# A change to a kernel

A Trainium2 kernel in Tile. Each change is traced through the code before it is run; then its result is given, and at the end why.

## The inputs

From the reference program:

~~~python
D_MODEL = 1024
BATCH = 1
SEQ = 512
DEPTH = 1
CHUNK = 64
Q_BLOCK = 128
EPS = 1e-6
MLA_HEADS = 8
MLA_NOPE = 64
MLA_ROPE = 32
MLA_V = 64
MLA_Q_RANK = 384
MLA_KV_RANK = 256
ROPE_BASE = 10000.0
MLA_WIDTH = MLA_HEADS * MLA_V
DSA_HEADS = 8
DSA_HEAD_DIM = 64
DSA_WIDTH = DSA_HEADS * DSA_HEAD_DIM
IDX_HEADS = 8
IDX_DIM = 32
TOPK_MAX = 256
REL_BUCKETS = 32
REL_MAX_DIST = 128
IN_SPLITS = (MLA_Q_RANK, MLA_KV_RANK, MLA_ROPE, MLA_WIDTH,
             DSA_WIDTH, DSA_WIDTH, DSA_WIDTH, DSA_WIDTH,
             IDX_HEADS * IDX_DIM, IDX_DIM, IDX_HEADS,
             D_MODEL, D_MODEL)
IN_TOTAL = sum(IN_SPLITS)
kernel_name = 'hybrid_mla_dsa_gated_parallel'
_drawn_inputs = setup_inputs
def setup_inputs(seed: int = 0) -> dict:
    key = jax.random.key(seed)
    ks = jax.random.split(key, 13)
    def dense(k, shape):
        return jax.random.normal(k, shape, jnp.float32) * shape[-2] ** -0.5
    def gain(k, shape):
        return 1.0 + 0.05 * jax.random.normal(k, shape, jnp.float32)
    return {
        'x': jax.random.normal(ks[0], (BATCH, SEQ, D_MODEL), jnp.float32),
        'norm_g': gain(ks[1], (DEPTH, D_MODEL)),
        'w_in': dense(ks[2], (DEPTH, D_MODEL, IN_TOTAL)),
        'g_q_lat': gain(ks[3], (DEPTH, MLA_Q_RANK)),
        'w_uq': dense(ks[4], (DEPTH, MLA_Q_RANK, MLA_HEADS * (MLA_NOPE + MLA_ROPE))),
        'g_kv_lat': gain(ks[5], (DEPTH, MLA_KV_RANK)),
        'w_ukv': dense(ks[6], (DEPTH, MLA_KV_RANK, MLA_HEADS * (MLA_NOPE + MLA_V))),
        'w_o_a': dense(ks[7], (DEPTH, MLA_WIDTH, D_MODEL)),
        'w_o_b': dense(ks[8], (DEPTH, DSA_WIDTH, D_MODEL)),
        'w_out': dense(ks[9], (DEPTH, D_MODEL, D_MODEL)),
        'rel_bias': 0.5 * jax.random.normal(ks[10], (REL_BUCKETS, DSA_HEADS), jnp.float32),
        'final_g': gain(ks[11], (D_MODEL,)),
    }
def setup_inputs(seed=0):
    import zlib
    import numpy as np
    out = dict(_drawn_inputs(seed))
    spreads = {}
    factors = {'norm_g': 4.559, 'g_q_lat': 8.0, 'g_kv_lat': 8.0, 'rel_bias': 3.131}
    for name, (base, spread) in spreads.items():
        noise = np.random.default_rng([zlib.crc32(name.encode()), seed]).standard_normal(out[name].shape)
        drawn = base * np.exp(spread * noise) if base else spread * noise
        out[name] = __import__('jax').numpy.asarray(drawn.astype(out[name].dtype))
    for name, factor in factors.items():
        out[name] = (out[name] * factor).astype(out[name].dtype)
    return out
~~~

## The kernel

This version passes the check below. Parts that the changes do not touch are left out, as marked.

~~~python
import math
import random
from contextlib import ExitStack
import numpy as np
import concourse.bass as bass
import concourse.tile as tile
from concourse import mybir
from concourse._compat import with_exitstack
F32 = mybir.dt.float32
F32R = mybir.dt.float32r
BF16 = mybir.dt.bfloat16
AF = mybir.ActivationFunctionType
ALU = mybir.AluOpType
AX = mybir.AxisListType
ET = mybir.EngineType
P = 128
S = 512
D = 1024
NK = D // P
NT = S // P
# ... lines 21 to 25 left out
EPS = 1e-6
# ... lines 27 to 30 left out
FILL = -3.0e38
# ... lines 32 to 45 left out
        self.buf, self.ap = buf, ap
# ... lines 47 to 59 left out
class Step:
    abias = 0.0
    late = 0.0
    moves = 0.0
    pair = False
    pbias = None
    def __init__(self, options, outs, ins):
        self.options, self.outs, self.ins = options, outs, ins
    def then(self, more):
        (eng, t, emit), = self.options
        self.options = [(eng, t, lambda: (emit(), more()))]
        return self
# ... lines 72 to 74 left out
class Until:
    def __init__(self, cond):
        self.cond = cond
# ... lines 78 to 93 left out
def put(*bufs):
    for b in bufs:
        b.home.used[b.cls] -= 1
        b.home.free.append(b)
class Thread:
    def __init__(self, gen, prio, nudge):
        self.gen, self.prio, self.nudge, self.req, self.alive = gen, prio, nudge, None, True
class Flow:
    @staticmethod
    def lat(src, dst):
# ... lines 104 to 107 left out
        return {"PE": 0.2, "ACT": 0.15, "DVE": 0.16, "POOL": 0.08}[src]
    def __init__(self):
        self.free = {"PE": 0.6, "ACT": 0.6, "DVE": 0.6, "POOL": 0.6, "SP": 0.6}
# ... lines 111 to 115 left out
    def spawn(self, gen, prio):
        t = Thread(gen, prio, self.draw.random() * NUDGE)
        self.threads.append(t)
        self.advance(t, None)
        return t
# ... lines 121 to 146 left out
    def shares(step, eng):
        return step.pair if eng == "DVE" else eng == "POOL" and bool(step.ins) and not step.moves
    def run(self, stop=None):
        while self.threads:
# ... lines 151 to 153 left out
            for t in sorted(self.threads, key=lambda t: t.prio):
# ... lines 155 to 165 left out
            for t in self.threads:
                if isinstance(t.req, Step):
                    for i, (eng, dur, emit) in enumerate(t.req.options):
                        s = self.start(t.req, eng)
                        key = ((self.settled(t.req, eng, s) if eng in SETTLE and s < math.inf else s) + BIAS * t.prio + t.nudge, t.prio)
                        if len(t.req.options) > 1:
                            fin = s + dur + {"POOL": self.pbias if t.req.pbias is None else t.req.pbias, "ACT": t.req.abias}.get(eng, 0.0)
                            cand = (fin, s, eng, dur, emit, key)
                        else:
                            cand = (0.0, s, eng, dur, emit, key)
# ... lines 176 to 181 left out
            t, (_, s, eng, dur, emit, _) = best
            emit()
# ... lines 184 to 206 left out
RAW_LAG = {"DVE": 0.125, "POOL": 0.1, "ACT": 0.1}
# ... lines 208 to 210 left out
PSQUARE = -50
SETTLE = {'PE': {'DVE': 2.0, 'ACT': 2.0, 'POOL': 2.0, 'SP': 1.0}, 'SP': {'DVE': 1.0, 'ACT': 1.0, 'POOL': 1.0}}
TC_ARGS = {}
@with_exitstack
def tile_block(ctx: ExitStack, tc: tile.TileContext, a: dict, out: bass.AP, bias_dram: bass.AP):
# ... lines 216 to 219 left out
    run, spawn = flow.run, flow.spawn
    ctx.enter_context(tc.manual_schedule(engines={ET.PE, ET.DVE, ET.Activation, ET.Pool, ET.SP}))
    def fixed(name, shape, dt=F32):
        return Buf(const.tile(shape, dt, name=name), name)
    slots = ctx.enter_context(tc.tile_pool(name="slots", bufs=1, reuse_waits="tile"))
    rounded = {"w", "wo", "xg", "h", "qs", "th", "lat", "op", "qpe", "ph", "vv", "ys", "mg", "oh", "hs"}
    uid = [0]
    def fresh(b, cls):
        uid[0] += 1
        return slots.tile([P, S], F32R if cls in rounded else F32, tag=b.name, name=f"{b.name}_{cls}{uid[0]}", bufs=1)
# ... lines 230 to 232 left out
    QHI = Pool_([fixed(f"qhi{i}", [P, S], F32R) for i in range(4)])
# ... lines 234 to 236 left out
    def in_ps(v):
        return id(v.buf) in ps_bufs
    def slot(cls, cap=None):
        return Get(SB, cls, cap)
    def bank(cls):
        return Get(PS, cls, {"mm": 3, "lg": 2, "pt": 2, "pv": 1, "e": 6}.get(cls))
    def sc(x):
        return x.ap if isinstance(x, View) else x
    def bufs(*vs):
        return [v.buf for v in vs if isinstance(v, View)]
    def act_opt(dst, src, func=AF.Copy, scale=None, bias=None, accum=None):
        t = (0.05 if in_ps(src) else 0.1) + 0.00083 * src.n + ((0.18 if in_ps(src) else 0.09) if accum is not None else 0) + (0.09 if isinstance(scale, View) else 0)
        def emit():
            if func == AF.Copy and scale is None:
                nc.scalar.copy(dst.ap, src.ap)
            else:
                kw = {}
                if scale is not None:
                    kw["scale"] = sc(scale)
                if bias is not None:
                    kw["bias"] = sc(bias)
                if accum is not None:
                    kw["accum_out"] = sc(accum)
                nc.scalar.activation(dst.ap, src.ap, func, **kw)
        return ("ACT", t, emit)
    def act(dst, src, func=AF.Copy, scale=None, bias=None, accum=None):
        step = Step([act_opt(dst, src, func, scale, bias, accum)], bufs(dst, accum), bufs(src, scale, bias))
        step.count = 2 if accum is not None else 1
        return step
    def soon(step):
        step.pbias = 0.0
        return step
    def tt(dst, x, y, op, engs=("DVE",)):
        opts = []
        for e in engs:
            if e == "DVE":
                opts.append(("DVE", 0.07 + 0.00104 * x.n, lambda: nc.vector.tensor_tensor(dst.ap, x.ap, y.ap, op=op)))
            else:
                opts.append(("POOL", 0.15 + 0.0021 * x.n, lambda: nc.gpsimd.tensor_tensor(dst.ap, x.ap, y.ap, op=op)))
        step = Step(opts, bufs(dst), bufs(x, y))
        step.pair = not (in_ps(x) or in_ps(y))
        return step
    BOTH = ("DVE", "POOL")
    def stt(dst, x, s, y, op0, op1):
        step = Step([("DVE", (0.13 if isinstance(s, View) else 0.07) + 0.00104 * x.n,
                      lambda: nc.vector.scalar_tensor_tensor(dst.ap, x.ap, sc(s), y.ap, op0=op0, op1=op1))],
                    bufs(dst), bufs(x, s, y))
        step.pair = not (in_ps(x) or in_ps(y))
        return step
    def ts(dst, x, s1, s2, op0, op1=None):
        t = 0.1 + (0.00104 if in_ps(x) else 0.00052) * x.n
        kw = {} if op1 is None else {"op1": op1}
        step = Step([("DVE", t, lambda: nc.vector.tensor_scalar(dst.ap, x.ap, sc(s1), s2, op0, **kw))],
                    bufs(dst), bufs(x, s1))
        step.pair = not in_ps(x) and x.n > 8
        return step
    def scale_by(dst, x, s, engs=BOTH):
        opts = []
        for e in engs:
            if e == "DVE":
                t = 0.1 + (0.00104 if in_ps(x) else 0.00052) * x.n
                opts.append((e, t, lambda: nc.vector.tensor_scalar(dst.ap, x.ap, s.ap, None, ALU.mult)))
            elif e == "POOL":
                opts.append((e, 0.25 + 0.00083 * x.n,
                             lambda: nc.gpsimd.tensor_scalar(dst.ap, x.ap, s.ap, 1.0, ALU.mult, ALU.mult)))
            else:
                opts.append(act_opt(dst, x, AF.Copy, s))
        step = Step(opts, bufs(dst), bufs(x, s))
        step.pair = not in_ps(x)
        return step
    def small_pow(dst, src, mul):
        yield Step([("POOL", 0.17, lambda: nc.gpsimd.tensor_scalar(dst.ap, src.ap, mul, EPS, ALU.mult, ALU.add))],
                   bufs(dst), bufs(src))
        yield power(dst)
    def power(dst):
        w = dst.n
        return Step([("POOL", 0.3 + 0.17 * w,
                      lambda: nc.gpsimd.tensor_tensor(dst.ap, dst.ap, neghalf.tile[:, :w], op=ALU.pow))],
                    bufs(dst), bufs(dst))
    def lo_part(lo, x, hi, engs=BOTH):
        return tt(lo, x, hi.f, ALU.subtract, ("DVE",) if in_ps(x) else engs)
    def split_scaled(hi, lo, x, c):
        yield act(hi, x, AF.Copy, scale=c)
        yield stt(lo, x, c, hi.f, ALU.mult, ALU.subtract)
    def pe(time, outs, ins, emit, count=1):
        step = Step([("PE", time, emit)], bufs(*outs), bufs(*ins))
        step.count = count
        return step
    def mm(ps, pairs, start, stop, more=False):
        def emit():
            for i, (l, r) in enumerate(pairs):
# ... lines 328 to 333 stand in the diff
        return pair[0][:, sl], pair[1][:, sl]
    def turn(parts):
# ... lines 336 to 342 stand in the diff
    def passed():
        for x in list(held):
            x[0] -= 1
            if not x[0]:
                held.remove(x)
                x[1]()
    def dma(dst, src):
        d, s = (v.ap if isinstance(v, View) else v for v in (dst, src))
# ... lines 351 to 353 left out
        return Step([("SP", n / 360000.0, lambda: (nc.sync.dma_start(d, s), passed()))], bufs(dst), bufs(src))
    def pool_dma(dst, src):
        s = src.ap if isinstance(src, View) else src
        step = Step([("POOL", 1.03, lambda: nc.gpsimd.dma_start(dst.ap, s))], bufs(dst), bufs(src))
        step.moves = 4.0 * dst.n * dst.ap.shape[0] / 360000
        yield step
    def act_dma(dst, src):
        step = Step([("ACT", 0.41, lambda: nc.scalar.dma_start(dst.ap, src))], bufs(dst), [])
        step.moves = 4.0 * dst.n * dst.ap.shape[0] / 360000
        return step
    def act_move(dst, src):
        d = dst.ap if isinstance(dst, View) else dst
        step = Step([("ACT", 0.3, lambda: nc.scalar.dma_start(d, src.ap))], bufs(dst), bufs(src))
        step.moves = 4.0 * src.n * src.ap.shape[0] / 360000
        return step
    def backward(v):
        a = v.ap
        (row, col) = a.ap
        return View(v.buf, bass.AP(a.tensor, a.offset + (col[1] - 1) * col[0], [row, [-col[0], col[1]]]))
    def pool_dma_out(dst, src):
        step = Step([("POOL", 1.03, lambda: nc.gpsimd.dma_start(dst, src.ap))], [], bufs(src))
        step.moves = 4.0 * src.n * src.ap.shape[0] / 360000
        yield step
    def memset(eng, v, value):
        n = {"DVE": 0.01, "POOL": 0.03}[eng] + 0.0005 * v.n
        e = nc.vector if eng == "DVE" else nc.gpsimd
        return Step([(eng, n, lambda: e.memset(v.ap, value))], bufs(v), [])
    ident = fixed("ident", [P, P])
    normg = fixed("normg", [P, NK])
    glat = fixed("glat", [P, 5])
    ropec = fixed("ropec", [P, S])
    ropes = fixed("ropes", [P, S])
    neghalf = fixed("neghalf", [P, 8])
    widx = fixed("widx", [P, NT, 8])
    kpe = [fixed(f"kpe{c}", [68, S], F32R) for c in "hl"]
    mask = [fixed(f"mask{i}", [P, P * (i + 1)]) for i in range(NT)]
    junk = fixed("junk", [P, S])
# ... lines 391 to 396 left out
    TOK = [slice(t * P, (t + 1) * P) for t in range(NT)]
    LO, HI = slice(0, 256), slice(256, 512)
    SCORED = slice(P, S)
    PIECES = (slice(256, S), slice(P, 256), slice(0, P))
    SWAP = [(k + 16) % 32 for k in range(32)]
    done = set()
    def is_done(*keys):
        return Until(lambda: all(k in done for k in keys))
    def setup():
# ... lines 406 to 409 left out
        x0.append(Buf(x0[0].tile, "x0"))
        yield act_dma(x0[1].all.f[:, LO], a["xT"][0][:, LO])
        xt[0] = x0[0]
        yield memset("DVE", zeros.all, 0.0)
        yield memset("DVE", neghalf.all, -0.5)
        yield act(warm.all, neghalf.all, AF.Exp)
    def warm_up():
        ps = yield bank("pv")
# ... lines 418 to 426 left out
    def setup_pool():
        yield memset("POOL", mask[0].all, 0.0)
        yield memset("POOL", mask[0][0:64, 64:128], MASK)
# ... lines 430 to 441 left out
        done.add("rope")
    xt, eraw, xg, ewq, ewkv, eql, hT = {}, {}, {}, {}, {}, {}, {}
    def loads():
        for kp in range(4):
            for kk in range(2):
# ... lines 447 to 451 left out
                else:
                    yield dma(x.all.f[:, HI], a["xT"][0][:, HI])
                    x0.append(x)
                    yield dma(normg.all, a["norm_g"])
                if kp == 0:
# ... lines 457 to 460 left out
                    ck = slice(328 * kk, 328 * kk + 328)
# ... lines 462 to 472 left out
            if kp == XAT:
                yield dma(ident.all, a["ident"])
                yield dma(glat.all, a["g_lat"])
                spawn(x_squares(), PSQ)
                yield is_done("x loads")
        for kp in range(4):
            r = yield Get(RAW)
            yield dma(r[:, :768], a["w_ql"][kp])
            for c in range(2):
                eraw["ql", 2 * kp + c] = r[:, QR * c : QR * c + QR], c == 1
        done.add("loads")
    def square_sum(xn, dst):
        x = xn.all.f
        step = act(x, x, AF.Square, accum=dst.all)
        step.options.append(("DVE", 0.19 + 0.00104 * x.n, lambda: nc.vector.tensor_tensor_reduce(
            x.ap, x.ap, x.ap, op0=ALU.mult, op1=ALU.add, scale=1.0, scalar=0.0, accum_out=dst.tile)))
        step.pair = True
        return step
    def x_squares():
        tiles = []
        def squares():
# ... lines 494 to 500 left out
            for t in range(NT):
                yield tt(ss[:, t : t + 1], ss8[t, 0].all, ss8[t, 1].all, ALU.add)
            yield from small_pow(rstd.all, ss[:, :NT], 1.0 / D)
            put(ss)
            ps = yield bank("pv")
            yield turn([(ps[:, TOK[t]], View(rstd, rstd.tile[:, t : t + 1].to_broadcast([P, P]))) for t in range(NT)])
# ... lines 507 to 509 left out
            rbc.append(r)
        spawn(squares(), PSQ)
        for t in range(NT):
            for half in range(2):
                xn = yield slot("xn")
                yield dma(xn.all.f, a["x"][TOK[t], half * 512 : (half + 1) * 512])
                tiles.append(xn)
        done.add("x loads")
    rbc = []
    def split_w(raw, w, dst, key, cls="w", cap=None, release=False, early=False, cast=None):
        hi = yield slot(cls, cap)
        lo = yield slot(cls, cap)
        if dst is ewq and key == 0:
            yield Step([("DVE", 0.1 + 0.00052 * w, lambda: nc.vector.tensor_scalar(
                hi.tile[:, :w], raw.ap, 1.0, None, ALU.mult))], [hi], bufs(raw))
        else:
            yield act(hi[:, :w], raw)
        if cast is not None:
            cast.append(hi)
        step = lo_part(lo[:, :w], raw, hi[:, :w])
        yield soon(step) if early else step
        if release:
            put(raw.buf)
        dst[key] = (hi, lo)
    first_x, first_low, x0, first_kv = {}, set(), [], []
    def early_x():
        for k in range(NK):
# ... lines 537 to 539 left out
            if k == 0:
                for i, piece in enumerate(PIECES):
# ... lines 542 to 545 left out
                    yield act(part[0][:, piece], x, AF.Copy, scale=normg[:, 0:1])
                    first_x[i] = part
                    yield stt(part[1][:, piece], x, normg[:, 0:1], part[0][:, piece].f, ALU.mult, ALU.subtract)
# ... lines 549 to 554 left out
    def early_w():
        for k in range(NK):
            yield Until(lambda: ("q", k) in eraw)
            raw, last = eraw["q", k]
            yield from split_w(raw, 256, ewq, k, "w", WCAP, last, True)
            yield Until(lambda: ("kv", k) in eraw and len(first_x) == len(PIECES))
            raw, last = eraw["kv", k]
            yield from split_w(raw, 328, ewkv, k, "w", WCAP, last, True, first_kv)
        for k in range(NK):
            yield Until(lambda: ("ql", k) in eraw)
            raw, last = eraw["ql", k]
            yield from split_w(raw, QR, eql, k, "w", 2 * NK, last, True)
    def early_mm():
        qi_ps, kv_ps = [], []
        for _ in range(2):
            qi_ps.append((yield bank("e")))
        for _ in range(NT):
            kv_ps.append((yield bank("e")))
        yield Until(lambda: 0 in ewq)
        for i, piece in enumerate(PIECES[:2]):
            yield Until(lambda: i in first_x)
            for m in range(2):
                yield mm(qi_ps[m][:, piece], [(ewq[0][0][:, m * P : m * P + P], first_x[i][0][:, piece])], not i, False)
        for k in range(NK):
            if k == 0:
                yield Until(lambda: 1 in first_low)
                xk = cut(first_x[1], SCORED)
                w = [cut(ewq[k], slice(m * P, m * P + P)) for m in range(2)]
# ... lines 583 to 612 left out
        for half in range(2):
# ... lines 614 to 627 left out
        hi = yield slot("h")
        lo = yield slot("h")
# ... lines 630 to 742 left out
            yield Step([("DVE", t, lambda: nc.vector.max(m8.tile, work.tile))], [m8], [work])
            yield Step([("DVE", t, lambda: nc.vector.match_replace(work.tile, m8.tile, work.tile, MARK))], [work], [m8])
# ... lines 745 to 763 left out
        for tp, o, c0, c1 in ((toep, oh[0], 0, 320), (toep2, oh[1], 320, 640)):
# ... lines 765 to 775 left out
        def __init__(self, src, widths, body, cls="w", cap=None, prep=None):
# ... lines 777 to 848 left out
    def proj2(first, second):
        parts, raws = {}, []
# ... lines 851 to 880 left out
        def times(n, ps, more=False):
# ... lines 882 to 904 left out
        def take(key, step, release=None):
# ... lines 906 to 911 left out
        def add(dst, ps, y):
            step = tt(dst, part(ps), y, ALU.add)
            return step.then(lambda: [passed_by.pop()() for _ in list(passed_by)])
# ... lines 915 to 943 left out
    def values2():
        parts, raws = {}, []
# ... lines 946 to 948 left out
        def split_t(n, x, release=None):
# ... lines 950 to 983 left out
        def times(n, ps, more=False):
            for k in range(4):
                yield Until(lambda: n in parts and (k, 0) in hs and (k, 1) in hs)
                pair = parts[n][k // 2]
                w = cut(pair, slice(256 * (k % 2), 256 * (k % 2) + 256))
                x = side(n, k)
                for i in range(2):
                    yield mm3(ps[:, 256 * i : 256 * i + 256], cut(x, slice(i * P, i * P + P)), w, k == 0 and i == 0 and not more, k == 3 and i == 1, more)
                if k % 2:
                    put(*pair)
        def body(job):
            out = []
            for _ in range(4):
                out.append((yield slot("pair")))
# ... lines 998 to 1002 left out
        def take(half, out):
            v = yield Get(VV)
            for u in range(2):
# ... lines 1006 to 1010 left out
                if half == 1 and u == 0:
                    step.options = [(e, t, lambda emit=emit: passed_by.append(emit)) for e, t, emit in step.options]
# ... lines 1013 to 1016 left out
        left[0] += 1
# ... lines 1018 to 1022 left out
    def in_pairs(item):
        waiting.append(item)
# ... lines 1025 to 1027 left out
    left = [0]
    def hT_done():
        left[0] -= 1
        if left[0] == 0:
            for pair in hT.values():
                put(*pair)
            done.add("projections")
    sig = {}
    def gate(name, c, how=proj):
        def take(ps):
            if in_ps(ps.all):
                s = yield slot("sig")
                yield act(s.all.f, ps.all, AF.Tanh, scale=0.5)
                put(ps)
            else:
                s = ps
                yield act(s.all.f, s.all.f, AF.Tanh, scale=0.5)
            if c in away and name == "w_ga":
                yield act_move(spilt(c), s.all.f)
                put(s)
                done.add(("spilt", c))
# ... lines 1049 to 1052 left out
    def spilt(c):
        return bass.AP(bias_dram.tensor, NH * NREL + c * P * S, [[S, P], [1, S]])
    def fetch_gates():
        yield is_done("projections")
        for c in away:
            yield is_done(("spilt", c))
# ... lines 1059 to 1062 left out
    def silu2(name, c, how=proj):
        def take(ps):
            z = yield slot("z")
            yield act(z.all.f, ps.all, AF.Tanh, scale=0.5)
            yield stt(z.all.f, z.all.f, 1.0, ps.all, ALU.add, ALU.mult)
# ... lines 1068 to 1071 left out
    def values(br, half):
# ... lines 1073 to 1075 left out
        def take(u):
            if u == 0:
                v = yield Get(VV)
                tile_of.append(v)
# ... lines 1080 to 1087 left out
            ready.append(u)
# ... lines 1089 to 1092 left out
        def body(chunk):
            def run(job):
                yield Until(lambda: 0 in job.parts and (br == "a" or len(hT) == NK))
                if chunk == 0:
                    for _ in range(2):
                        banks.append((yield bank("mm")))
                per = nk // chunks
                for k in range(per * chunk, per * chunk + per):
                    part, o = divmod(k - per * chunk, 2)
                    yield Until(lambda: part in job.parts and (br == "b" or 3 + k in lat))
                    x = lat[3 + k] if br == "a" else hT[k]
                    w = cut(job.parts[part], slice(256 * o, 256 * o + 256))
                    for t in range(NT):
                        c = slice(256 * (t % 2), 256 * (t % 2) + 256)
                        yield mm3(banks[t // 2][:, c], cut(x, TOK[t]), w, k == 0 and t % 2 == 0, k == nk - 1 and t % 2 == 1)
                    if o == 1:
                        put(*job.parts[part])
# ... lines 1110 to 1120 left out
        else:
            left[0] += 1
# ... lines 1123 to 1132 left out
    def qpe_job():
        lat_users[0] += 1
        def take(ps, m):
            qr = yield slot("tmp", TCAP)
            yield from rope(qr.all.f, ps.all, slice(0, P))
# ... lines 1138 to 1143 left out
        def body(job):
            for m in range(2):
                ps = yield bank("mm")
                for k in range(3):
                    yield Until(lambda: m in job.parts and k in lat)
                    yield mm3(ps.all, cut(job.parts[m], slice(k * P, (k + 1) * P)), whole(lat[k]), k == 0, k == 2)
                put(*job.parts[m])
# ... lines 1151 to 1153 left out
    def mla_job(j):
        lat_users[0] += 1
        def take(ps, kind):
# ... lines 1157 to 1162 left out
            for part, t in enumerate((hi, lo)):
# ... lines 1164 to 1168 left out
                second.append(s)
# ... lines 1170 to 1174 left out
            yield is_done("rope", "kpe") if kind else Until(lambda: (2 * j + 1) // 4 in qpe)
            for b, pair in enumerate((first, second)):
                h = 2 * j + b
                pr = slice(32 * (h % 4), 32 * (h % 4) + 32)
# ... lines 1179 to 1187 left out
        def body(job):
            for kind in (0, 1):
                ps = yield bank("mm")
                n = 2 if kind else 3
                for k in range(n):
                    yield Until(lambda: kind in job.parts and 3 * kind + k in lat)
                    yield mm3(ps.all, cut(job.parts[kind], slice(k * P, (k + 1) * P)), whole(lat[3 * kind + k]), k == 0, k == n - 1)
                if not kind:
                    put(*job.parts[0])
                spawn(take(ps, kind), 7)
            put(*job.parts[1])
# ... lines 1199 to 1202 left out
    def attend(br, h, probs, ready, prio):
        y = (ya if br == "a" else yb)
        j, b = divmod(h, 2)
        turned = {}
        def turn_tile(kt, hi, lo):
            rows = range(kt, NT) if kt < 2 else (2, 3)
            yield Until(lambda: all(i in ready for i in rows))
            tp = yield bank("pt")
            if kt < 2:
                yield turn([(tp[:, TOK[i]], probs[i][:, TOK[kt]]) for i in rows])
            else:
                yield turn([(tp[:, P : 2 * P], probs[3][:, TOK[3]])] + [(tp[:, TOK[i]], probs[i][:, TOK[2]]) for i in rows])
            n0 = 0 if kt == 0 else P
            yield act(hi[:, n0:], tp[:, n0:])
            yield lo_part(lo[:, n0:], tp[:, n0:], hi[:, n0:])
            put(tp)
            turned[kt] = (hi, lo)
        lock = yield Get(LOCK)
        for kt in range(3):
            hi = yield slot("ph", PHCAP)
            lo = yield slot("ph", PHCAP)
            spawn(turn_tile(kt, hi, lo), prio)
        put(lock)
        group = br, h // 4
# ... lines 1227 to 1238 stand in the diff
        own, oth = slice(64 * b, 64 * b + 64), slice(64 - 64 * b, 128 - 64 * b)
        t = yield slot("tmp", TCAP)
        yield act(t.all.f[own, :], ps[oth, :])
        if j not in y:
            y[j] = yield slot("y")
        yield tt(y[j].all.f[own, :], ps[own, :], t.all.f[own, :], ALU.add)
        put(ps, t)
        done.add((br, h))
    class Sums:
        def __init__(self, group):
            self.group, self.have, self.done, self.left, self.buf = group, 0, False, len(group), None
        def at(self, i):
            if self.buf is None:
                self.buf = yield Get(SMALL)
            c = i - self.group[0]
            return self.buf[:, c : c + 1]
        def normalise(self, i, p, engs=None):
# ... lines 1256 to 1258 left out
            if i == self.group[0]:
                t = self.buf.tile
                yield Step([("DVE", 0.07, lambda: nc.vector.reciprocal(t[:, 4 : 4 + n], t[:, 0:n]))], [self.buf], [self.buf])
                self.done = True
            else:
                yield Until(lambda: self.done)
            c = 4 + i - self.group[0]
            step = scale_by(p, p, self.buf[:, c : c + 1], engs or NORM)
            step.abias = NORM_BIAS if engs else 0.0
            yield step
            self.left -= 1
            if not self.left:
                put(self.buf)
    def sums_of_head():
        return {i: s for s in (Sums(g) for g in GROUPS) for i in s.group}
    def prob_tiles(cls, cap):
        s = []
        for _ in range(3):
# ... lines 1277 to 1282 stand in the diff
        yield Until(lambda: ("a", h, 0) in operands and ("a", h, 1) in operands)
# ... lines 1284 to 1311 stand in the diff
        put(*slots)
    lanes = {"a": set(), "b": set()}
    def dsa_jobs(j, how=proj):
        def take_q(ps):
            yield Until(lambda: ("a", NH - 1, 0) in operands)
            q = yield Get(QHI)
            q2 = yield Get(QHI)
            lo = yield slot("op")
            yield from split_scaled(q.all, lo.all, ps.all, HD ** -0.5)
            put(ps)
            first, second = slice(0, 64), slice(64, 128)
# ... lines 1323 to 1328 left out
        def take_k(ps):
            first, second = slice(0, 64), slice(64, 128)
# ... lines 1331 to 1336 left out
            for part in (hi, lo):
                k = yield slot("op")
                for rows in (first, second):
                    yield dma(k[rows, :].f, part[first, :].f)
                yield dma(part[first, :].f, part[second, :].f)
                pairs.append(k)
# ... lines 1343 to 1347 left out
    def dsa_base(h):
        yield is_done("bias", *(("mask", i) for i in range(1, NT)))
        yield Until(lambda: h < 2 or ("b", h - 2) in done)
        bias = yield slot("bias")
        step = dma(bias.all.f, bass.AP(bias_dram.tensor, h * NREL + 1, [[1, P], [1, S]]))
        step.late = 1.5
        yield step
        slots, probs = yield from prob_tiles("p", 6)
        for i in range(NT):
            n = P * (i + 1)
            yield tt(probs[i], backward(bias.all.f[:, :n]), mask[i].all, ALU.add, BOTH)
        put(bias)
        bases[h] = (slots, probs)
    def dsa_head(h):
        j, b = divmod(h, 2)
        prio = PHEAD + 1 + 0.01 * h
        yield Until(lambda: ("b", h, 0) in operands and ("b", h, 1) in operands and h in bases)
# ... lines 1365 to 1390 stand in the diff
    def lane(br, head, b):
        for h in range(b, NH, 2):
            yield from head(h)
    ysplit = {}
    def y_gate(br, j):
        name = "w_za" if br == "a" else "w_zb"
        y = ya if br == "a" else yb
        yield Until(lambda: (br, 2 * j) in done and (br, 2 * j + 1) in done and (name, j) in zt)
        z = zt[name, j]
        yield tt(y[j].all.f, y[j].all.f, z.all.f, ALU.mult, BOTH)
        put(z)
        yield is_done("pairs")
        hi = yield slot("ys")
        lo = yield slot("ys")
# ... lines 1405 to 1409 left out
        hi = yield slot("mg")
        lo = yield slot("mg")
        yield act(hi[:, :n], x)
        yield soon(lo_part(lo[:, :n], x, hi[:, :n]))
        dst[key] = (hi, lo)
    def merged(m, s):
        x = s.all.f
        if m < 4:
            yield soon(tt(x[:, HI], x[:, LO], x[:, HI], ALU.subtract, BOTH))
            yield from split_m(x, S, left1, m)
# ... lines 1420 to 1422 left out
        yield from split_m(x, S, left2, m)
# ... lines 1424 to 1427 left out
        yield soon(tt(y[:, LO], x[:, HI], b[:, HI], ALU.subtract, BOTH))
        yield soon(tt(y[:, HI], y[:, LO], b[:, LO], ALU.add, BOTH))
        put(base[m])
        yield soon(tt(x[:, LO], x[:, LO], y[:, LO], ALU.subtract, BOTH))
        yield from split_m(y, S, left3, m)
# ... lines 1433 to 1438 left out
    def branch_out(br, m):
        def take(ps):
            s = sig["w_g" + br, m]
            yield stt(s.all.f, s.all.f, 1.0, ps.all, ALU.add, ALU.mult)
            put(ps)
            if br == "b":
                other = sig["w_ga", m]
                yield soon(tt(s.all.f, s.all.f, other.all.f, ALU.add, BOTH))
                put(other)
                yield from merged(m, s)
        def body(job):
            ps = yield bank("mm")
            for k in range(4):
                yield Until(lambda: 0 in job.parts and (br, k) in ysplit)
                yield mm3(ps.all, cut(job.parts[0], slice(k * P, (k + 1) * P)), whole(ysplit[br, k]), k == 0, k == 3)
            put(*job.parts[0])
# ... lines 1455 to 1468 left out
    def split_b(raw, key, last):
        hi = yield slot("wo", 32)
        lo = yield slot("wo", 32)
        yield act(hi.all, raw)
        yield soon(lo_part(lo.all, raw, hi.all))
        if last:
            put(raw.buf)
        right[key] = (hi, lo)
    def out_job(product, c):
        h, g = {1: (0, 0), 2: (0, 1), 3: (1, 1), 4: (0, 1), 6: (0, 0)}.get(product, (0, 0))
        def prep(job):
# ... lines 1480 to 1483 left out
            elif product in (5, 7):
                t = yield slot("wsum")
                yield soon(tt(t.all.f, raw[1], raw[0], ALU.subtract, BOTH))
# ... lines 1487 to 1490 left out
            else:
                for i in range(2):
                    yield Until(lambda: 2 * c + i in sums and (product == 6 or (6, 2 * c + i) in right))
                    t = sums[2 * c + i].all.f
                    yield soon(tt(t, raw[i], t, ALU.add if product == 6 else ALU.subtract, BOTH))
# ... lines 1496 to 1504 left out
        Job(src, [512, 512], None, prep=prep)
    xr, fg = {}, {}
    def final_loads():
        yield Until(lambda: 0 in left3)
        for t in range(NT):
            for half in range(2):
                x = yield slot("xr")
                yield dma(x.all.f, a["x"][TOK[t], half * 512 : (half + 1) * 512])
                xr[t, half] = x
        for half in range(2):
            f = yield slot("fg")
            yield dma(f.all.f, a["final_g"][half * 512 : (half + 1) * 512].partition_broadcast(P))
            fg[half] = f
# ... lines 1518 to 1566 stand in the diff
            if t == 1 and half:
                yield Step([("ACT", 0.06, lambda: nc.scalar.dma_start(dst, x.ap))], [], bufs(x))
            else:
                yield dma(dst, x)
    def product(n, banks, left, cols, more=False):
        for k in range(4):
            yield Until(lambda: k in left and (n, k) in right)
            for i in range(2):
                x = cut(left[k], slice(cols + i * P, cols + i * P + P))
                yield mm3(banks[i].all, x, whole(right[n, k]), k == 0 and not more, k == 3, more)
            put(*right[n, k])
    def z_parts(z, i):
        return [(z[1], 0, 256), (z[2], 256, 512)] if i else [(z[0], 0, 512)]
    def output():
        x, w, y, z, v = [], [], [], [], []
        def get_banks(group):
            for _ in range(2):
                group.append((yield bank("o")))
        def keep_half(ps, dst, i, release):
            s = yield slot("part")
            yield act(s.all.f, ps.all, AF.Copy, scale=0.5)
            if release:
                put(ps)
            dst[i] = s
        one, seven = {}, {}
# ... lines 1592 to 1594 left out
        for i in range(2):
            spawn(keep_half(x[i], one, i, False), 0)
        yield from get_banks(w)
        yield from product(7, w, left1, 256)
        for i in range(2):
            spawn(keep_half(w[i], seven, i, True), 0)
        for k in range(4):
            put(*left1[k])
        yield Until(lambda: len(one) == 2)
# ... lines 1604 to 1612 stand in the diff
            put(y[i])
            yield soon(tt(u3, u3, u2, ALU.add, BOTH))
            for t, half, u in ((2 + i, 1, u3), (2 + i, 0, u3), (i, 1, u2)):
                r = xr[t, half].all.f
                yield soon(tt(r, r, u, ALU.add, BOTH))
                done.add(("sum", t, half))
            put(one[i], seven[i])
        for i in range(2):
            spawn(partial(i), 0)
        yield from get_banks(z)
        z.append((yield bank("o")))
        for k in range(4):
            yield Until(lambda: k in left3 and (5, k) in right)
            for i in range(2):
                x = cut(left3[k], slice(256 + i * P, 256 + i * P + P))
                for ps, c0, c1 in z_parts(z, i):
                    yield mm3(ps[:, c0:c1], x, cut(right[5, k], slice(c0, c1)), k == 0, k == 3)
            put(*right[5, k])
        for k in range(4):
            put(*left3[k])
# ... lines 1633 to 1654 stand in the diff
        kind, n = item[:2].lower(), item[2:]
        how = proj if item[0].islower() else lambda *tile: in_pairs(tile)
        if kind == "ga" or kind == "gb":
            gate("w_" + kind, int(n), how)
        elif kind == "za" or kind == "zb":
            silu2("w_" + kind, int(n), how)
        elif kind == "pe":
            qpe_job()
        elif kind == "ma":
# ... lines 1664 to 1672 left out
    for m in range(2 * NK):
        branch_out("ab"[m // NK], m % NK)
        for _ in range(OUT_AT.count(m)):
# ... lines 1676 to 1708 left out
NORM = ('DVE', 'POOL', 'ACT')
NORM_B = ('DVE', 'ACT')
NORM_BIAS = -0.5
GROUPS = ((0, 1, 2, 3),)
NWARM = 14
WARM = 0.22
XAT = 3
QPOOL = 1
PHCAP = 8
WCAP = 8
TCAP = 5
PTOPK = 15.0
PSCORE = 13.0
# ... lines 1722 to 1728 stand in the diff
PSUMS = 8.0
PCAP = 10
PASSED = {7: 2, 8: 2, 9: 2, 10: 6}
SUMS_AT = ("a", 5)
AWAY = (0, 1, 2, 3, 4, 5, 6, 7)
def _shape_constants():
    half = RD // 2
    freqs = (np.float32(10000.0) ** (-np.arange(half, dtype=np.float32) / np.float32(half))).astype(np.float32)
    ang = np.arange(S, dtype=np.float32)[:, None] * freqs[None, :]
# ... lines 1738 to 1746 left out
    tile_of, half = np.arange(S) // P, np.arange(S) % P // CHUNK
    rows = np.arange(NT)[:, None] == tile_of[None, :]
    chunk = np.stack([rows * (half == 0), rows * (half == 1) * np.float32(MASK)]).astype(np.float32)
    return {"ident": np.eye(P, dtype=np.float32), "ropec": ropec, "ropes": ropes,
# ... lines 1751 to 1756 left out
def _layout(x, norm_g, w_in, g_q_lat, w_uq, g_kv_lat, w_ukv, w_o_a, w_o_b, w_out, rel_bias, final_g):
# ... lines 1758 to 1768 left out
    for name, o, n in (("w_za", OFF_ZA, MW), ("w_zb", OFF_ZB, MW), ("w_qb", OFF_QB, MW), ("w_kb", OFF_KB, MW),
                       ("w_ga", OFF_GA, D), ("w_gb", OFF_GB, D)):
# ... lines 1771 to 1788 left out
def kernel(**inputs):
# ... lines 1790 to 1794 left out
    out = nc.dram_tensor("out", (S, D), F32, kind="ExternalOutput").ap()
# ... lines 1796 to 1799 left out
    return r.results[0]["out"].reshape(1, S, D)
~~~

## The check

Each version is built for the chip and then run in the instruction-level simulator with its race detector on. The run must end, and the outputs must be finite and agree with the reference within bounds. A version can fail by a data race, a semaphore race, a deadlock, NaN or inf, wrong values, a read of memory that it has not written, or a refusal by the build. The simulator fills memory that was never written with NaN and refuses most reads of bytes that still belong to an earlier tile. Tile gives a tile its slot at its first write; tiles of one tag take their slots in the order in which the code first writes them, while other ready work may be reordered; a deadlock over slots is found when the kernel is built.

## Change 1, to the kernel above

~~~diff
--- before.py
+++ after.py
@@ -328,6 +328,12 @@
                 nc.tensor.matmul(ps.ap, l.ap, r.ap, start=start and i == 0, stop=stop and i == len(pairs) - 1, skip_group_check=more)
         t = len(pairs) * (0.0133 + pairs[0][1].n / 2400)
         return pe(t, [ps], [v for p in pairs for v in p], emit, len(pairs))
+    def spans(columns):
+        t, before = 0.0, S
+        for n in columns:
+            t += 0.11 if n <= P and before <= P else 0.0133 + n / 2400
+            before = n
+        return t
     def mm3(ps, w, x, start, stop, more=False):
         return mm(ps, [(w[0], x[0]), (w[0], x[1]), (w[1], x[0])], start, stop, more)
     def cut(pair, sl):
@@ -336,7 +342,7 @@
         def emit():
             for d, s in parts:
                 nc.tensor.transpose(d.ap, s.ap, ident.tile)
-        return pe(0.107 * len(parts), [d for d, _ in parts], [s for _, s in parts] + [ident.all], emit, len(parts))
+        return pe(0.109 * len(parts), [d for d, _ in parts], [s for _, s in parts] + [ident.all], emit, len(parts))
     held = []
     def hold(n, emit):
         return lambda: held.append([n, emit])
@@ -1227,12 +1233,19 @@
         yield Until(lambda: len(turned) == 3 and group in vv)
         ps = yield bank("pv")
         v4 = vv[group][:, h % 4, :, :]
-        for kt, pt, src, dst in ((0, 0, slice(0, S), slice(0, S)), (1, 1, slice(P, S), slice(P, S)),
-                                 (2, 2, slice(256, S), slice(256, S)), (3, 2, slice(P, 256), slice(384, S))):
-            hi, lo = turned[pt]
-            yield mm(ps[:, dst], [(v4[:, kt, :], hi[:, src]), (v4[:, kt, :], lo[:, src])], kt == 0, kt == 3)
-            if kt != 2:
-                put(hi, lo)
+        parts = {0: (0, slice(0, S), slice(0, S)), 1: (1, slice(P, S), slice(P, S)),
+                 2: (2, slice(256, S), slice(256, S)), 3: (2, slice(P, 256), slice(384, S))}
+        for kts in ((0,), (1, 3), (2,)):
+            seq = []
+            for c in range(2):
+                for kt in kts:
+                    pt, src, dst = parts[kt]
+                    seq.append((ps[:, dst], v4[:, kt, :], turned[pt][c][:, src]))
+            def emit():
+                for n, (o, v, p) in enumerate(seq):
+                    nc.tensor.matmul(o.ap, v.ap, p.ap, start=kts[0] == 0 and n == 0, stop=kts[0] == 2 and n == 1, skip_group_check=len(kts) > 1)
+            yield pe(spans(p.n for _, _, p in seq), [ps.all], [v for _, a_, p in seq for v in (a_, p)], emit, len(seq))
+            put(*turned[kts[0]])
         vv_users[group] -= 1
         if vv_users[group] == 0:
             put(vv[group])
@@ -1277,6 +1290,26 @@
             s.append((yield slot(cls, cap)))
         v = [x.all.f for x in s]
         return s, [v[0][:, 0:128], v[1][:, 0:256], v[0][:, 128:512], v[2]]
+    def logits_of(ps, rows, i):
+        c = sum(P * (r + 1) for r in rows if r < i)
+        return ps[:, c : c + P * (i + 1)]
+    def shared(ps, rows):
+        left = [len(rows)]
+        def release():
+            left[0] -= 1
+            if not left[0]:
+                put(ps)
+        return release
+    def logits(ps, rows, parts):
+        seq = []
+        for n, (q, k) in enumerate(parts):
+            for i in rows:
+                seq.append((logits_of(ps, rows, i), q(i), k(P * (i + 1)), n == 0 and i == rows[0], n == len(parts) - 1))
+        def emit():
+            for o, q, k, start, stop in seq:
+                nc.tensor.matmul(o.ap, q.ap, k.ap, start=start, stop=stop, skip_group_check=len(rows) > 1)
+        return pe(spans(k.n for _, _, k, _, _ in seq), [ps.all],
+                  [v for _, q, k, _, _ in seq for v in (q, k)], emit, len(seq))
     def mla_head(h):
         j, b = divmod(h, 2)
         prio = PHEAD + 0.01 * h
@@ -1284,28 +1317,23 @@
         (qh, ql), (kh, kl) = operands["a", h, 0], operands["a", h, 1]
         slots, probs = yield from prob_tiles("p", 6)
         ready, sums = set(), sums_of_head()
-        def soft(i, ps):
-            n = P * (i + 1)
+        def soft(i, lg, release):
             mx = yield Get(SMALL)
-            yield Step([("DVE", 0.07 + 0.00104 * n, lambda: nc.vector.tensor_reduce(
-                mx.tile[:, 1:2], ps.tile[:, :n], op=ALU.max, axis=AX.X, negate=True))], [mx], [ps])
+            yield Step([("DVE", 0.07 + 0.00104 * lg.n, lambda: nc.vector.tensor_reduce(
+                mx.tile[:, 1:2], lg.ap, op=ALU.max, axis=AX.X, negate=True))], [mx], [lg.buf])
             den = yield from sums[i].at(i)
-            yield act(probs[i], ps[:, :n], AF.Exp, bias=mx[:, 1:2], scale=1.0, accum=den)
-            put(ps, mx)
+            yield act(probs[i], lg, AF.Exp, bias=mx[:, 1:2], scale=1.0, accum=den)
+            release()
+            put(mx)
             yield from sums[i].normalise(i, probs[i])
             ready.add(i)
-        for i in ORDER:
-            nn = P * (i + 1)
+        for rows in ORDER:
             ps = yield bank("lg")
-            def emit():
-                o = ps.tile[:, :nn]
-                q0, q1 = qh.tile[:, TOK[i]], ql.tile[:, TOK[i]]
-                k0, k1 = kh.tile[:, :nn], kl.tile[:, :nn]
-                nc.tensor.matmul(o, q0[0:100], k0[0:100], start=True, stop=False)
-                nc.tensor.matmul(o, q0[0:96], k1[0:96], start=False, stop=False)
-                nc.tensor.matmul(o, q1[0:96], k0[0:96], start=False, stop=True)
-            yield pe(3 * (0.0133 + nn / 2400), [ps.all], [qh.all, ql.all, kh.all, kl.all], emit, 3)
-            spawn(soft(i, ps), prio)
+            parts = [(qh, kh, 100), (qh, kl, 96), (ql, kh, 96)]
+            yield logits(ps, rows, [(lambda i, q=q, n=n: q[0:n, TOK[i]], lambda nn, k=k, n=n: k[0:n, :nn]) for q, k, n in parts])
+            release = shared(ps, rows)
+            for i in rows:
+                spawn(soft(i, logits_of(ps, rows, i), release), prio)
         put(qh, ql, kh, kl)
         lanes["a"].add(h)
         yield from attend("a", h, probs, ready, prio)
@@ -1365,26 +1393,26 @@
         qb, (kh, kl) = operands["b", h, 0], operands["b", h, 1]
         slots, probs = bases[h]
         ready, sums = set(), sums_of_head()
-        def soft(i, ps):
-            n = P * (i + 1)
+        def soft(i, lg, release):
             mx = yield Get(SMALL)
             p = probs[i]
-            step = Step([("DVE", 0.1 + 0.00104 * n, lambda: nc.vector.tensor_tensor_reduce(
-                p.ap, ps.tile[:, :n], p.ap, op0=ALU.add, op1=ALU.min, scale=-1.0, scalar=-FILL,
-                accum_out=mx.tile[:, 1:2]))], [mx, p.buf], [ps])
+            step = Step([("DVE", 0.1 + 0.00104 * lg.n, lambda: nc.vector.tensor_tensor_reduce(
+                p.ap, lg.ap, p.ap, op0=ALU.add, op1=ALU.min, scale=-1.0, scalar=-FILL,
+                accum_out=mx.tile[:, 1:2]))], [mx, p.buf], [lg.buf])
             step.count = 2
             yield step
-            put(ps)
+            release()
             den = yield from sums[i].at(i)
             yield act(p, p, AF.Exp, bias=mx[:, 1:2], scale=-1.0, accum=den)
             put(mx)
             yield from sums[i].normalise(i, p, NORM_B)
             ready.add(i)
-        for i in ORDER:
-            nn = P * (i + 1)
+        for rows in ORDER:
             ps = yield bank("lg")
-            yield mm(ps[:, :nn], [(qb[:, TOK[i]], kh[:, :nn]), (qb[:, TOK[i]], kl[:, :nn])], True, True)
-            spawn(soft(i, ps), prio)
+            yield logits(ps, rows, [(lambda i: qb[:, TOK[i]], lambda nn, k=k: k[:, :nn]) for k in (kh, kl)])
+            release = shared(ps, rows)
+            for i in rows:
+                spawn(soft(i, logits_of(ps, rows, i), release), prio)
         put(qb, kh, kl)
         yield from attend("b", h, probs, ready, prio)
         put(*slots)
@@ -1518,49 +1546,49 @@
         done.add("final")
     ssf = [fixed(f"ssf{t}", [P, 4]) for t in range(NT)]
     rg = {}
-    def finish(t, half, c0, c1, ps, nth, last, keep=False):
+    def finish(t, half, c0, c1, ps, nth, keep=False):
         r = xr[t, half].all.f[:, c0:c1]
         yield stt(r, ps[:, c0:c1], 0.5, r, ALU.mult, ALU.add)
         if not keep:
             put(ps)
         done.add(("read", t, nth))
-        if last:
-            yield Until(lambda: t in partial_sum)
-            s = partial_sum[t]
-            step = Step([("DVE", 0.1 + 0.00104 * r.n, lambda: nc.vector.tensor_tensor_reduce(
-                junk.tile[:, : r.n], r.ap, r.ap, op0=ALU.mult, op1=ALU.add, scale=1.0, scalar=s.tile[:, 0:1],
-                accum_out=s.tile[:, 1:2]))], [junk, s], [r.buf, s])
-            step.count = 2
-            yield step
-            done.add(("sq", t, nth))
-            yield is_done(("sum", t))
-        else:
-            spawn(square(t, r, nth), PSQUARE)
+        spawn(square(t, r, nth), PSQUARE)
         if (t, half) not in rg:
             rg[t, half] = yield slot("rg")
         yield stt(rg[t, half].all.f[:, c0:c1], r, D ** 0.5, fg[half].all.f[:, c0:c1], ALU.mult, ALU.mult)
         done.add(("g", t, nth))
-    partial_sum = {}
-    def square(t, r, nth):
-        yield act(junk[:, : r.n], r, AF.Square, accum=ssf[t][:, nth : nth + 1])
+    def add_first(t, half, c0, c1, ps):
+        r = xr[t, half].all.f[:, c0:c1]
+        yield stt(ps[:, c0:c1], r, 2.0, ps[:, c0:c1], ALU.mult, ALU.add)
+        done.add(("added", t, half, c0))
+    def finish_twice(t, half, c0, c1, ps, nth):
+        r = ps[:, c0:c1]
+        spawn(square(t, r, nth, 0.5), PSQUARE)
+        if (t, half) not in rg:
+            rg[t, half] = yield slot("rg")
+        yield stt(rg[t, half].all.f[:, c0:c1], r, 0.5 * D ** 0.5, fg[half].all.f[:, c0:c1], ALU.mult, ALU.mult)
+        done.add(("g", t, nth))
+        yield is_done(("sq", t, nth))
+        put(ps)
+    def square(t, r, nth, scale=None):
+        yield act(junk[:, : r.n], r, AF.Square, scale=scale, accum=ssf[t][:, nth : nth + 1])
         done.add(("sq", t, nth))
     def scale_out(t, count):
         rs = yield Get(SMALL)
-        yield Until(lambda: ("sq", t, 0) in done and ("sq", t, 1) in done)
-        yield ts(rs[:, 0:1], ssf[t][:, 0:1], ssf[t][:, 1:2], D * EPS, ALU.add, ALU.add)
-        r = rs[:, 0:1]
-        if count == 3:
-            if t < 2:
-                partial_sum[t] = rs
-                yield is_done(("sq", t, 2))
-                r = rs[:, 1:2]
-            else:
-                yield is_done(("sq", t, 2))
-                yield tt(r, r, ssf[t][:, 2:3], ALU.add)
-        done.add(("sum", t))
+        *early, last = {0: (0, 1), 1: (0, 1, 2), 2: (1, 0), 3: (1, 2, 0)}[t]
+        yield is_done(*(("sq", t, n) for n in early))
+        f = [ssf[t][:, n : n + 1] for n in early]
+        r, most = rs[:, 0:1], rs[:, 1:2]
+        if len(f) == 1:
+            yield ts(most, f[0], D * EPS, None, ALU.add)
+        else:
+            yield ts(most, f[0], f[1], D * EPS, ALU.add, ALU.add)
+        yield is_done(("sq", t, last))
+        rest = ssf[t][:, last : last + 1]
+        yield ts(r, rest, most, None, ALU.add)
         yield power(r)
         yield Until(lambda: all(("g", t, i) in done for i in range(count)))
-        for half, engs in ((0, ("ACT",) if t == 0 else ("DVE",)), (1, ("ACT",))):
+        for half, engs in ((0, ("DVE",)), (1, ("ACT",))):
             x = rg[t, half].all.f
             yield scale_by(x, x, r, engs)
             dst = out[TOK[t], half * 512 : (half + 1) * 512]
@@ -1604,9 +1632,12 @@
         yield from product(2, x, left2, 0, True)
         yield is_done("final")
         for i in range(2):
-            spawn(finish(i, 0, 0, 512, x[i], 0, False), 0)
+            spawn(finish(i, 0, 0, 512, x[i], 0), 0)
         yield from get_banks(y)
         yield from product(6, y, left3, 0)
+        def add_when_read(i, c0, c1, ps):
+            yield is_done(("read", 2 + i, 1 + (c0 > 0)), ("sum", i, 1))
+            yield from add_first(i, 1, c0, c1, ps)
         def partial(i):
             u2, u3 = one[i].all.f, seven[i].all.f
             yield stt(u2, y[i].all, 0.5, u2, ALU.mult, ALU.add)
@@ -1633,22 +1664,25 @@
         for i in range(2):
             yield is_done(("sum", 2 + i, 1))
             for ps, c0, c1 in z_parts(z, i):
-                spawn(finish(2 + i, 1, c0, c1, ps, 1 + (c0 > 0), False, True), 0)
+                spawn(finish(2 + i, 1, c0, c1, ps, 1 + (c0 > 0), True), 0)
         yield from get_banks(v)
         yield from product(4, v, left2, 256)
         for k in range(4):
             put(*left2[k])
         for i in range(2):
             yield is_done(("sum", 2 + i, 0))
-            spawn(finish(2 + i, 0, 0, 512, v[i], 0, False), 0)
+            spawn(finish(2 + i, 0, 0, 512, v[i], 0), 0)
             spawn(scale_out(2 + i, 2 + i), 0)
         for i in range(2):
             for ps, c0, c1 in z_parts(z, i):
-                yield is_done(("read", 2 + i, 1 + (c0 > 0)), ("sum", i, 1))
+                spawn(add_when_read(i, c0, c1, ps), 0)
+        for i in range(2):
+            for ps, c0, c1 in z_parts(z, i):
+                yield is_done(("added", i, 1, c0))
                 for k in range(4):
                     yield Until(lambda: k in left4 and (3, k) in right)
                     yield mm3(ps[:, c0:c1], tuple(v[:, i * P : i * P + P] for v in left4[k]), cut(right[3, k], slice(c0, c1)), False, k == 3, True)
-                spawn(finish(i, 1, c0, c1, ps, 1 + (c0 > 0), c0 > 0), 0)
+                spawn(finish_twice(i, 1, c0, c1, ps, 1 + (c0 > 0)), 0)
             spawn(scale_out(i, 2 + i), 0)
     outs = [(p, c) for p, n in ((1, 2), (7, 4), (2, 2), (6, 2), (5, 4), (4, 2), (3, 2)) for c in range(n)]
     for item in QUEUE.split():
@@ -1722,7 +1756,7 @@
 PFILL = 14.0
 PHEAD = 4.0
 OUT_AT = (0, 2, 4, 8, 10, 11, 13)
-ORDER = [0,1,2,3]
+ORDER = ((2, 0), (1,), (3,))
 QUEUE = 'ga0 ga1 pe ma0 va0 ga2 za0 ma1 va1 ga3 za1 ma2 ga4 za2 ma3 ga5 za3 sb0 zb0 ga6 ga7 sb1 VB GB0 GB1 sb2 zb1 GB2 GB3 sb3 zb2 GB4 GB5 ou zb3 gb6 ou gb7 ou'
 LATE = 0.5
 SLOW = 1.36
~~~

### Trace

1. Hunks in order.
- `spans` is a new time estimate. It touches no memory.
- `turn` changes 0.107 to 0.109.
- `attend` regroups the eight value matmuls on one "pv" bank as `((0,), (1, 3), (2,))`, with new start/stop flags and new `put` points for the "ph" slots.
- `logits_of`, `shared` and `logits` are new. Two rows may now share one "lg" bank, with a counted release.
- `mla_head` and `dsa_head`: `soft` takes a view `lg` and a `release`; the loops run over `rows in ORDER`.
- `finish` loses `last`. `add_first` and `finish_twice` are new, `square` gains `scale`, and `scale_out` is rewritten on `ssf` columns and `rs[:, 0:2]`.
- `output`: `add_when_read` is new, product 3 waits on "added", and its results go to `finish_twice`.
- `ORDER = ((2, 0), (1,), (3,))`.

2. The estimates change the order in which `Flow` picks steps. Data order rests on the `Until` conditions, on bank/slot gets and on Tile's tracking of emitted accesses, so no wait is lost there.

3. `attend` flags. Group (0,): `seq` = (0:512, hi), (0:512, lo); `start` is true only at n == 0, so the first matmul clears the bank's bits and writes all 512 columns. Group (1, 3): c = 0 gives columns 128:512 with `turned[1][0]`, then 384:512 with `turned[2][0][:, 128:256]`; c = 1 repeats this with the lo parts. `start` is False and the bits are set, so all add. Group (2,): columns 256:512 from `turned[2]`, stop at n == 1. Products match the old set: kt 0 to 3, hi and lo each, same source and destination slices. Only the order of addition changes.

4. Are "ph" slots released too early? `put(*turned[kts[0]])` frees turned[0], then turned[1], then turned[2]. kt 3 reads turned[2] in the second group, one group before it is put. Each pair is freed once. `emit` closes over `seq` and `kts`, but `run` calls `emit()` before the generator resumes, so it sees its own trip's values. This closes.

5. Layout of the shared "lg" bank. rows = (2, 0), i = 2: the sum over r < 2 is 128, so columns are 128:512. i = 0: offset 0, columns 0:128. Total 512 fp32 = 2048 bytes, exactly one bank, with no overlap. Rows (1,) take 0:256 and rows (3,) take 0:512.

6. Do two groups open in one bank wipe each other? In `mla_head` `seq` is (row 2, K=100, start), (row 0, K=100, no start), then both rows with ql/kh combinations at K=96, stop on the last part. The Trainium skill's PSUM page states that a start clears the bits of the whole bank and that a later matmul without it overwrites where bits are clear. Row 0's first matmul meets bits cleared by row 2's start, and row 2 set only columns 128:512, so row 0 overwrites. Its next two add. Both outputs span all 128 partitions and use disjoint columns. Only `i == rows[0]` carries start, so there is no second clear. `skip_group_check` is true for the two-row case.

7. Operands. The parts are (qh, kh, 100), (qh, kl, 96), (ql, kh, 96), identical to the removed q0·k0, q0·k1, q1·k0. The lambdas bind q, k and n by default arguments, so the comprehension does not leave all three at the last value. In `dsa_head`, `k=k` binds kh and kl; qb is constant for the head. The step's inputs are built from the same views, so every operand buffer is declared.

8. Release of the shared bank. `shared` starts at 2 for (2, 0). Each `soft` calls `release()` once: after the Exp in MLA, after the tensor_tensor_reduce in DSA. The bank goes back only after both readers are emitted. `release` is passed as an argument, so the next trip's rebinding cannot reach it.

9. DVE may reduce one row while ACT exponentiates the other in the same bank. Would that collide? The access is by two engines to one tile, and Tile serializes same-bank pairs of different engines within a tensor. The cost is time only.

10. Can the shared bank deadlock? A `soft` thread holds the bank while it needs a SMALL buffer and, in MLA, a den column. The wait for the other rows' sums belongs to `normalise`, called after `release()` in both heads. Rows 1 and 3 can therefore get a bank although row 0's normalisation needs them. Part of `normalise` is left out, but its call stands after the release. probs[0] and probs[2] share tile v[0] at 0:128 and 128:512, disjoint.

11. `finish`: all callers drop `last`; t = 2, 3 half 1 pass `keep=True`. The removed branch waited on the two-part key `("sum", t)`, and its setter went too. The remaining waits use the three-part key, which `partial` sets for (2+i, 1), (2+i, 0), (i, 1).

12. `add_first` writes PSUM from DVE: `ps = 2r + ps`. It has one PSUM input, one SBUF input and fp32 output, which is legal. Does the product 3 matmul then add on top? Product 5 wrote z[0][0:512], z[1][0:256] and z[2][256:512] with a start at k == 0, so the bits of exactly those columns are set; engine writes leave the bits alone per the PSUM page. Product 3 has start False on the same columns, thus accumulates onto z + 2r.

13. Order around it. `add_when_read` waits for `("read", 2+i, 1+(c0>0))`, set after `finish` has emitted its read of the same ps, and for `("sum", i, 1)`, so xr[i, 1] already holds the other products. The PE loop waits for `("added", i, 1, c0)`: keys (0, c0=0), (1, 0), (1, 256), matching the three spawned adders. They depend on nothing PE issues later, so no cycle appears.

14. Value check. Old: r + 0.5(z + p3). New bank: z + 2r + p3, twice that. `square` with scale 0.5 gives the right square; `0.5 * D ** 0.5` gives the right rg. The bank is put only after the stt and after `("sq", t, nth)`, so both PSUM reads are emitted first. GpSimd is not involved with PSUM.

15. rg for t = 1 half 1 is requested by two threads. The first asks before four mm3 steps of the second part are issued, the second after them. A double get needs the slot pool to stay exhausted meanwhile; its capacity is left out. The old `finish` made the same unguarded test after one DVE step, so the exposure is a small residual one, with no failure shown.

16. `scale_out`. t=0: early [0], last 1. t=1: [0, 1], last 2. t=2: [1], last 0. t=3: [1, 2], last 0. Written nth: t=0 {0,1}, t=1 {0,1,2}, t=2 {1,0}, t=3 {1,2,0}. All columns are written before being read and none is missed. The single case gives f + D·EPS, the double f0 + f1 + D·EPS; then `rest + most` into r. `ts` accepts a float s1 through `sc`, and `power(r)` works on one column. The half-0 scaling on DVE reads SBUF only.

17. Banks: x is freed by `finish`, w by `keep_half`, y by `partial`; z keeps three and v takes two. That demand is unchanged, and z is freed by `finish_twice`.

18. Weighing. No certain fault is found. The riskiest new access is the DVE write into the kept z banks followed by accumulation; `yield is_done(("added", i, 1, c0))` and the bits set by product 5 close it. Some doubt stays with the group flags and the left-out slot capacities. The forecast is that the version should pass.

Verdict before the run: it passes the check (chance of passing: 87 in 100).

### Result

The version passed the check.

## Why change 1 passed

A near version was refused by the build:

~~~text
AssertionError: tensor_scalar on nc.gpsimd: op0=add and op1=pow must each be one of bypass, add, subtract, mult, max, min, is_equal, is_gt, is_ge, is_le, is_lt, the Pool engine's TENSOR_SCALAR op set (neuron-cc: NCC_IXCG966 "Instruction engine check failed (Pool)"; a bit-vector op pair is a Vector-engine-only form there, NCC_IBIR766). not_equal and the bit-vector ops run on nc.vector.tensor_scalar; divide, pow, mod and abs_max on neither engine's tensor_scalar
  line 1832, in kernel: tile_block(tc, aps, out, bias_dram)
  line 1740, in tile_block: run()
  line 183, in run: emit()
  line 1588, in <lambda>: yield Step([("POOL", 0.5, lambda: nc.gpsimd.tensor_scalar(
~~~

From that version to this one:

~~~diff
--- before.py
+++ after.py
@@ -1586,6 +1586,6 @@
         yield is_done(("sq", t, last))
         rest = ssf[t][:, last : last + 1]
-        yield Step([("POOL", 0.5, lambda: nc.gpsimd.tensor_scalar(
-            r.ap, rest.ap, most.ap, -0.5, ALU.add, ALU.pow))], [rs], [rs, ssf[t]])
+        yield ts(r, rest, most, None, ALU.add)
+        yield power(r)
         yield Until(lambda: all(("g", t, i) in done for i in range(count)))
         for half, engs in ((0, ("DVE",)), (1, ("ACT",))):
~~~

The new product-3 path for tiles 0 and 1 could most easily give wrong values. `add_first` writes `2r + ps` into the kept z banks, and PE then accumulates with start False. Two things keep it right. Product 5 began each of these column ranges with `k == 0`, so the written bits are set, and a Vector write does not change them (Trainium skill, PSUM page). `yield is_done(("added", i, 1, c0))` puts the matmuls after that write. The doubling is undone by `square(t, r, nth, 0.5)` and `0.5 * D ** 0.5`.

The near version shows a second place, in `scale_out`. It fused the last addition and the inverse root into one `nc.gpsimd.tensor_scalar(..., -0.5, ALU.add, ALU.pow)`. The build refused it: the message says that both ops must be in the Pool engine's TENSOR_SCALAR set, which lacks pow, and that pow runs on neither engine's `tensor_scalar`.

This version splits the work. `yield ts(r, rest, most, None, ALU.add)` adds on Vector. `yield power(r)` raises to the power through `nc.gpsimd.tensor_tensor(..., neghalf.tile[:, :w], op=ALU.pow)`, a form the build accepts here. The rule comes from the message. Neither version was run on a chip.

The trace in hindsight. The forecast was right. Steps 12 to 14 decided it for the z banks, and steps 5 to 8 for the shared "lg" bank.

Step 15 is false in "The old `finish` made the same unguarded test after one DVE step". For the second part of tile 1, `last` was true. The old code there ran two DVE steps, the `stt` and the `tensor_tensor_reduce`, with waits on `partial_sum` and `("sum", t)`, before it tested `rg`.

Step 16 took `power(r)` as working "on one column", which holds: the old `scale_out` already called it in the passing kernel. The near version was refused in a different instruction, the fused `tensor_scalar` with pow, which the version traced here does not contain.

The pass settles, for this build and simulator run, the group flags and the slot capacities. The double request for "rg" rests on a left-out capacity and showed no failure.

To carry over. When a change rewrites a reduction tail with small Pool or Vector instructions, check each ALU op against the set allowed for that instruction form as well as for the engine: here pow passes in `tensor_tensor` on Pool and is refused in `tensor_scalar`. When a Vector write seeds a PSUM bank before accumulation, check that an earlier matmul left the bits of those columns set.
